# A change to a kernel

A Trainium2 kernel in Tile for eight cores. Each change is traced through the code before it is run; then its result is given, and at the end why.

## The inputs

From the reference program:

~~~python
D_MODEL = 2048
BATCH = 1
SEQ = 256
DEPTH = 1
CHUNK = 64
HEAD_DIM = 64
D_SSD = D_MODEL
D_RWKV = D_MODEL
D_MIX = D_SSD + D_RWKV
SSD_HEADS = D_SSD // HEAD_DIM
SSD_GROUPS = 4
SSD_HPG = SSD_HEADS // SSD_GROUPS
SSD_STATE = 128
CONV_WIDTH = 4
D_XBC = D_SSD + 2 * SSD_GROUPS * SSD_STATE
RWKV_HEADS = D_RWKV // HEAD_DIM
DECAY_LORA = 96
AAA_LORA = 96
GATE_LORA = 256
D_RWKV_IN = 3 * D_RWKV + DECAY_LORA + AAA_LORA + GATE_LORA
D_IN = D_SSD + D_XBC + SSD_HEADS + D_RWKV_IN
D_FF = -(-8 * D_MODEL // (3 * 256)) * 256
RMS_EPS = 1e-6
GATED_NORM_EPS = 1e-5
GN_EPS = 64e-5
kernel_name = "hymba_style_ssd_rwkv7_hybrid_block"
_first_inputs = setup_float32
_narrow_inputs = setup_float32
~~~

The reference program's inputs, by name, type and shape, before any split over the cores:

~~~text
x: bfloat16 [1, 256, 2048]
norm1_g: bfloat16 [1, 2048]
w_in: bfloat16 [1, 2048, 11744]
ssd_conv_w: bfloat16 [1, 4, 3072]
ssd_conv_b: bfloat16 [1, 3072]
ssd_dt_bias: bfloat16 [1, 32]
ssd_A_log: bfloat16 [1, 32]
ssd_D: bfloat16 [1, 32]
ssd_norm_g: bfloat16 [1, 2048]
rwkv_mu: bfloat16 [1, 6592]
rwkv_w0: bfloat16 [1, 2048]
rwkv_w2: bfloat16 [1, 96, 2048]
rwkv_a0: bfloat16 [1, 2048]
rwkv_a2: bfloat16 [1, 96, 2048]
rwkv_g2: bfloat16 [1, 256, 2048]
rwkv_k_k: bfloat16 [1, 2048]
rwkv_k_a: bfloat16 [1, 2048]
rwkv_r_k: bfloat16 [1, 2048]
rwkv_gn_w: bfloat16 [1, 2048]
rwkv_gn_b: bfloat16 [1, 2048]
w_out: bfloat16 [1, 4096, 2048]
norm2_g: bfloat16 [1, 2048]
w_gate: bfloat16 [1, 2048, 5632]
w_up: bfloat16 [1, 2048, 5632]
w_down: bfloat16 [1, 5632, 2048]
norm_f_g: bfloat16 [2048]
~~~

## The kernel

This version passes the check below. Parts that the changes do not touch are left out, as marked.

~~~python
import numpy as np
import ml_dtypes
import concourse.bass as bass
import concourse.tile as tile
from concourse import mybir
F32 = mybir.dt.float32
BF = mybir.dt.bfloat16
AF = mybir.ActivationFunctionType
OP = mybir.AluOpType
AX = mybir.AxisListType
GROUPS = [list(range(8))]
ALL8 = ("core_a", "core_b", "hbm")
D = 2048
O_Z, O_XS, O_B, O_C, O_DT = 0, 2048, 4096, 4608, 5120
O_R = 5152
O_K, O_V, O_L = O_R + 2048, O_R + 4096, O_R + 6144
DC = 0.6065306597126334
PR_G1, PR_MU, PR_MUL = 0, 8, 11
PR_W0, PR_A0, PR_KK, PR_KA, PR_RK, PR_CBX, PR_CWX, PR_CBB, PR_CWB, PR_SNG = 0, 1, 2, 3, 4, 5, 6, 10, 11, 15
def input_shard_spec():
    s8 = (None, ALL8)
    return {
        "ssd_dt_bias": s8, "ssd_A_log": s8, "ssd_D": s8, "ssd_norm_g": s8,
        "rwkv_w0": s8, "rwkv_a0": s8, "rwkv_k_k": s8, "rwkv_k_a": s8, "rwkv_r_k": s8,
        "rwkv_gn_w": s8, "rwkv_gn_b": s8,
        "rwkv_w2": (None, None, ALL8), "rwkv_a2": (None, None, ALL8), "rwkv_g2": (None, None, ALL8),
        "w_gate": (None, None, ALL8), "w_up": (None, None, ALL8), "w_down": (None, ALL8, None),
    }
# ... lines 29 to 31 left out
    def add(name, a):
        off[name] = (sum(c.shape[1] for c in cols), a.shape[1])
        cols.append(a.astype(np.float32))
# ... lines 35 to 51 left out
def kernel(tc, ins, outs):
    nc = tc.nc
    out = outs[0]
    V, S, G, T, SP = nc.vector, nc.scalar, nc.gpsimd, nc.tensor, nc.sync
# ... lines 56 to 65 left out
    with ExitStack() as es:
# ... lines 67 to 74 left out
        def psA(name, shape=(128, 512), dt=F32):
            return pA.tile(list(shape), dt, name=name, tag="a")
        def psB(name, shape=(128, 512), dt=F32):
            return pB.tile(list(shape), dt, name=name, tag="b")
        def st(name, shape, dt=BF):
            return wp.tile(list(shape), dt, name=name)
        def st0(name, shape, dt=BF):
            return p0.tile(list(shape), dt, name=name)
        def stt(tag, name, shape, dt=BF, bufs=2):
            return wp.tile(list(shape), dt, name=name, tag=tag, bufs=bufs)
        def wtile(name, shape, off, dt=BF):
            return wt.tile(list(shape), dt, name=name, offset=off)
        O_WL, O_X, O_XT = 49152, 49152 + 2304, 49152 + 2304 + 8192
        O_LOR, O_CS = O_XT + 8192, O_XT + 12288
        def after(a, b):
            tc.add_manual_dep(a.ins, b.ins.name, mybir.DependencyInfo(mybir.DependencyClass.Sync, mybir.DependencyReason.DATA), reason="pace")
        x = ins["x"]
        x_sb = wtile("x_sb", [128, 2, D], O_X)
        xT = wtile("xT", [128, 16, 256], O_XT)
# ... lines 94 to 104 left out
        S.dma_start(out=cst[:, 0:130], in_=c_dram[:, 0:130])
        S.dma_start(out=prow[PR_G1:PR_G1 + 8, :], in_=ins["norm1_g"][0, :].rearrange("(r c) -> r c", c=256))
        def C(name):
            o, n = coff[name]
            return cst[:, o:o + n]
        ident = C("ident")
        pid = SP.partition_id()
        grp = pid // 2
# ... lines 113 to 120 left out
        def wload(name, base):
            t = wtile(name, [128, 16, 256], len(wreg) * 8192)
            wreg[name] = t
            ds = []
            for q in range(2):
                ds.append(SP.dma_start(out=t[:, q * 8:(q + 1) * 8, :], in_=w_in[:, q * 8:(q + 1) * 8, bass.ds(pid * 256 + base, 256)]))
            return t, ds
        wK, _ = wload("wK", O_K)
        wR, _ = wload("wR", O_R)
        G.dma_start(out=small[64:68, 0:1], in_=ins["ssd_dt_bias"][0, :].unsqueeze(1))
        G.dma_start(out=small[64:68, 1:2], in_=ins["ssd_A_log"][0, :].unsqueeze(1))
        for r, n in ((PR_W0, "rwkv_w0"), (PR_A0, "rwkv_a0"), (PR_KK, "rwkv_k_k"), (PR_KA, "rwkv_k_a"), (PR_RK, "rwkv_r_k")):
            G.dma_start(out=prow2[r:r + 1, :], in_=ins[n][:, :])
# ... lines 134 to 150 left out
        V.memset(nh[:], -0.5)
        def rsqrt(dst, src, scale, eps, n, behind=None):
            ts = V.tensor_scalar(dst, src, scale, eps, op0=OP.mult, op1=OP.add)
            if behind is not None:
                after(ts, behind)
            return G.tensor_tensor(dst, dst, nh[:, 0:n], op=OP.pow)
# ... lines 157 to 160 left out
        u = x_sb
        xj = xT[:].rearrange("p a b -> p (a b)")
        HD = D // 2
        S.activation(xj[:, 0:HD], x_sb[:, 0, 0:HD], AF.Square, accum_out=ss[:, 0, 0:1])
        V.tensor_tensor_reduce(out=xj[:, HD:D], in0=x_sb[:, 0, HD:], in1=x_sb[:, 0, HD:], scale=1.0, scalar=0.0,
                               op0=OP.mult, op1=OP.add, accum_out=ss[:, 0, 1:2])
        S.activation(xj[:, D:2 * D], x_sb[:, 1, :], AF.Square, accum_out=ss[:, 1, 0:1])
        V.tensor_tensor(sc[:, 0:1], ss[:, 0, 0:1], ss[:, 0, 1:2], op=OP.add)
        pow0 = rsqrt(rs[:, 0:1], sc[:, 0:1], 1.0 / D, 1e-6, 1)
        def gset(dst, val):
            after(G.memset(dst, val), pow0)
        pcp = psB("pcp", [128, 2, 32], BF)
        for i in range(2):
            T.transpose(pcp[:, i, :], prow[:, i * 128:(i + 1) * 128], ident[0:32, 0:32])
        pca = st("pca", [128, 2, 32], F32)
        V.tensor_copy(pca[:], pcp[:])
        pda = st("pda", [128, 2, 4], F32)
        V.tensor_scalar(pda[:], pca[:, :, PR_MU:PR_MU + 4], -1.0, 1.0, op0=OP.mult, op1=OP.add)
        for tt in range(2):
            tps = []
            for hf in range(2):
                us_ = u[:, tt, hf * HD:(hf + 1) * HD], x_sb[:, tt, hf * HD:(hf + 1) * HD]
                if tt and hf:
                    S.activation(*us_, AF.Copy, scale=rs[:, tt:tt + 1])
                else:
                    ul = V.tensor_scalar(*us_, rs[:, tt:tt + 1], None, op0=OP.mult)
                tp = psA("tp", [128, 8, 128], BF)
                for k in range(8):
                    T.transpose(tp[:, k, :], u[:, tt, (hf * 8 + k) * 128:(hf * 8 + k + 1) * 128], ident)
                tps.append(tp)
            if tt == 0:
                rsqrt(rs[:, 1:2], ss[:, 1, 0:1], 1.0 / D, 1e-6, 1, ul)
            for hf in range(2):
                tp = tps[hf]
                for q in range(2):
                    r0 = PR_G1 + hf * 4
                    na = 0 if q == 0 or tt == 0 else 4
                    for k in range(na):
                        S.activation(xT[:, hf * 8 + 1 + 2 * k, tt * 128:(tt + 1) * 128], tp[:, 1 + 2 * k, :], AF.Copy, scale=pca[:, 1, r0 + k:r0 + k + 1])
                    if na < 4:
                        b0 = q + 2 * na
                        V.tensor_tensor(
                            xT[:, hf * 8 + b0:hf * 8 + 8:2, tt * 128:(tt + 1) * 128], tp[:, b0:8:2, :],
                            pca[:, q, r0 + na:r0 + 4].unsqueeze(2).to_broadcast([128, 4 - na, 128]), op=OP.mult)
        def proj(ps, w, c0, m=128, ks=range(16)):
            for k in ks:
                T.matmul(ps[0:m, :], w[:, k, c0:c0 + m], xT[:, k, :], start=(k == 0), stop=(k == 15))
        def shift_gen(name, w, row, r, pss=None):
            a = stt("sha", name + "_a", [128, 2, 256])
            b = stt("shb", name + "_b", [128, 2, 257])
            V.memset(b[:, :, 0:1], 0.0)
            for i in range(2):
                if pss:
                    ps = pss[i]
                else:
                    ps = psA(name + "ps", [128, 256])
                    proj(ps, w, i * 128, ks=range(8))
                    yield
                    proj(ps, w, i * 128, ks=range(8, 16))
                S.activation(a[:, i, :], ps[:], AF.Copy, scale=pda[:, i, row:row + 1])
                V.tensor_scalar(b[:, i, 1:257], ps[:], pca[:, i, PR_MU + row:PR_MU + row + 1], None, op0=OP.mult)
                V.tensor_tensor(r[:, i, :], a[:, i, :], b[:, i, 0:256], op=OP.add)
                yield
        psL = psA("psL", [128, 256])
        psK = [psA("k0ps", [128, 256]) for _ in range(2)]
        lk = ((psL, wL, 0, 68), (psK[0], wK, 0, 128), (psK[1], wK, 128, 128))
        for tt, b in ((0, 0), (0, 1), (1, 0), (0, 2), (1, 1), (1, 2)):
            ps, w, c0, m = lk[b]
            cols = slice(tt * 128, tt * 128 + 128)
            for k in range(16):
                T.matmul(ps[0:m, cols], w[:, k, c0:c0 + m], xT[:, k, cols], start=(k == 0), stop=(k == 15))
        lb = st("lb", [64, 257])
        V.memset(lb[:, 0:1], 0.0)
# ... lines 234 to 254 left out
        def P(i, r):
            return pc[:, i, r:r + 1]
        pcp = psB("pcp2", [128, 2, 32], BF)
        for i in range(2):
            tr = T.transpose(pcp[:, i, :], prow2[:, i * 128:(i + 1) * 128], ident[0:32, 0:32])
            if i == 0:
                after(tr, lo_done)
# ... lines 262 to 270 left out
        for tt in range(2):
# ... lines 272 to 277 left out
        for t in (tw, ad, sg):
            gset(t[64:128], 0.0)
        got_lora = S.activation(tw[0:64], lor[:, 5:7, :], AF.Tanh)
        V.tensor_copy(ad[0:64], lor[:, 4:6, :])
        late = []
        def ld(dst, src, paced=None):
            d = SP.dma_start(out=dst, in_=src)
            late.append(d)
            after(d, lo_done)
            return d
# ... lines 288 to 294 left out
        def rowb(name, src):
            t = st(name, [128, 256])
            ld(t[:], src.partition_broadcast(128))
            return t
        gnw = rowb("gnw", ins["rwkv_gn_w"][0, :])
        gnb = rowb("gnb", ins["rwkv_gn_b"][0, :])
        wZ, zd = wload("wZ", O_Z)
        Dr = st("Dr", [128, 4])
        ld(Dr[:], ins["ssd_D"][0, :].partition_broadcast(128))
# ... lines 304 to 315 left out
        def ldb(dst, src):
            d = SP.dma_start(out=dst, in_=src)
            after(d, big[-2])
            big.append(d)
        wO = st0("wO", [128, 4, D])
        wg = ins["w_gate"][0].rearrange("(k p) c -> p k c", p=128)
# ... lines 322 to 324 left out
        def load_gu(q, j, dep=None):
            w = (wg, wu)[j]
            t = wtile("wF%d%d" % (q, j), [128, 8, 704], (q * 2 + j) * 11264)
            wGU.append(t)
            for s in range(2):
                ldb(t[:, s * 4:s * 4 + 4, :], w[:, q * 8 + s * 4:q * 8 + s * 4 + 4, :])
                if dep is not None:
                    after(big[-1], dep)
        def load_down(dep):
            wD.extend(wtile("wD%d" % j, [128, D], O_XT + (j - 4) * 4096) for j in (4, 5))
            G.memset(wD[5][64:128, :], 0.0)
            for j in range(6):
                n = 128 if j < 5 else 64
                ldb(wD[j][0:n, :], ins["w_down"][0][j * 128:j * 128 + n, :])
                after(big[-1], dep)
# ... lines 340 to 342 left out
        next(gR)
        pcp = psB("pcp3", [128, 2, 32], BF)
        for i in range(2):
            tr = T.transpose(pcp[:, i, :], prow3[:, i * 128:(i + 1) * 128], ident[0:32, 0:32])
        V.tensor_copy(pc[:, :, 5:32], pcp[:, :, 5:32])
        V.tensor_scalar(hcb[:, :, 0:1], pc[:, :, PR_CBX:PR_CBX + 1], 0.5, None, op0=OP.mult)
        V.tensor_scalar(hcb[:, :, 1:2], pc[:, :, PR_CBB:PR_CBB + 1], 0.5, None, op0=OP.mult)
        dgs = {}
        def diagonals(cwr, i, eng):
            for j in range(4):
                dgs[cwr, i, j] = dg = stt("cvd", "cvd%d%d%d" % (cwr, i, j), [128, 128], bufs=9)
                eng.tensor_scalar(dg[:], ident, P(i, cwr + j), None, op0=OP.mult)
        thw = wtile("thw", [128, 2, 256], O_CS, F32)
        tha = st("tha", [128, 2, 256])
# ... lines 357 to 370 left out
        def halves(t, i):
            return t[:, i, :].rearrange("p (b c) -> p b c", b=2)
        for i in range(2):
            for j in range(2):
                T.matmul(pw[:, i, :], w2p[:, j, i * 128:(i + 1) * 128], tw[:, j, :], start=(j == 0), stop=(j == 1))
            S.activation(thw[:, i, :], pw[:, i, :], AF.Tanh, scale=0.5, bias=pd[:, i, 4:5])
            V.tensor_scalar(thw[:, i, :], thw[:, i, :], 0.5, 0.5, op0=OP.mult, op1=OP.add)
            V.tensor_tensor_scan(cs[:, i].rearrange("p b c -> p (b c)"), rst[:, 0:2, :].rearrange("p a b -> p (a b)"),
                                 thw[:, i, :], 0.0, op0=OP.mult, op1=OP.add)
        for i in range(2):
            for j in range(2):
                T.matmul(pa[:, i, :], a2p[:, j, i * 128:(i + 1) * 128], ad[:, j, :], start=(j == 0), stop=(j == 1))
            S.activation(tha[:, i, :], pa[:, i, :], AF.Tanh, scale=0.5, bias=pd[:, i, 5:6])
        for i in range(2):
            S.activation(Wc[:, i, :, 2:130], cs[:, i], AF.Exp, scale=-DC)
            V.scalar_tensor_tensor(bh[:, i, :], tha[:, i, :], 1.0, kkr[:, i, :], op0=OP.add, op1=OP.mult)
            S.activation(Wi[:, i], cs[:, i], AF.Exp, scale=DC)
            for e in range(2):
                sl = slice(e * 64, e * 64 + 64)
                V.tensor_tensor(arz[sl, 2 * i + e, :, 0, :], halves(kkr, i)[sl], Wc[sl, i, :, 1:129], op=OP.mult)
            V.scalar_tensor_tensor(halves(bh, i), halves(bh, i), -0.5, Wi[:, i], op0=OP.mult, op1=OP.mult)
        dcol_i = S.activation(dcol[:], cs[:, :, 0, 127], AF.Exp, scale=-DC)
        next(gR)
        next(gR, None)
        for r, i in ((PR_CWB, 0), (PR_CWX, 0), (PR_CWX, 1)):
            diagonals(r, i, G)
        def c4(t):
            return t[:].rearrange("p a (b c) -> p a b c", b=2)
        rk = st("rk", [128, 2, 256])
        def prep():
            for i in range(2):
                S.activation(kp[:, i, :], tha[:, i, :], AF.Identity, scale=pd[:, i, 6:7], bias=pd[:, i, 7:8])
            V.tensor_tensor(kp[:], kp[:], kk0[:], op=OP.mult)
            V.tensor_tensor(c4(kh), c4(kp), Wi[:], op=OP.mult)
            for e in range(2):
                sl = slice(e * 64, e * 64 + 64)
                V.tensor_tensor(arz[sl, e::2, :, 1, :], c4(rr)[sl], Wc[sl, :, :, 2:130], op=OP.mult)
            G.tensor_tensor(ar[:, :, 1, 0, :], c4(kkr)[:, :, 1], Wc[:, :, 1, 1:129], op=OP.mult)
            G.tensor_tensor(ar[:, :, 1, 1, :], c4(rr)[:, :, 1], Wc[:, :, 1, 2:130], op=OP.mult)
            after(S.activation(sg[0:64], lor[:, 0:4, :], AF.Tanh, scale=0.5), dcol_i)
        def bc4(name):
            return C(name).unsqueeze(1).to_broadcast([128, 4, 128])
        def ev(eng, dst, src):
            if eng is S:
                S.activation(dst, src, AF.Copy)
            else:
                V.tensor_copy(dst, src)
        Ak, Rk, Rb, P2, P2T, Mo2 = {}, {}, {}, {}, {}, {}
        def score(name, c, src, ar_):
            ps = psB(name, [128, 4, 128])
            for h in range(4):
                T.matmul(ps[:, h, :], src[:, h // 2, c * 128:c * 128 + 128], arz[:, h, c, ar_, :], start=True, stop=True)
            return ps
        def mm4(name, l, r):
            ps = psB(name, [128, 4, 128])
            for h in range(4):
                T.matmul(ps[:, h, :], l[:, h, :], r[:, h, :], start=True, stop=True)
            return ps
        def sb4(name):
            return stt("ch", name, [128, 4, 128], bufs=15)
        def mask_scores(slow, c, dst, ps, mask, scaled=False):
            if slow:
                for h in range(4):
                    if scaled:
                        S.activation(dst[:, h, :], ps[:, h, :], AF.Copy, scale=rn2[:, c, h:h + 1])
                if not scaled:
                    S.activation(dst[:], ps[:], AF.Copy)
                G.tensor_tensor(dst[:], dst[:], bc4(mask), op=OP.mult)
            elif scaled:
                for h in range(4):
                    V.scalar_tensor_tensor(dst[:, h, :], ps[:, h, :], rn2[:, c, h:h + 1], C(mask), op0=OP.mult, op1=OP.mult)
            else:
                V.tensor_tensor(dst[:], ps[:], bc4(mask), op=OP.mult)
        def rk_score(c, masked):
            pr_ = score("sR", c, kh, 1)
            Rk[c] = wtile("Rk%d" % c, [128, 4, 128], O_X + 5120 + c * 2048)
            masked(Rk[c], pr_, "u")
        def rb_score(c, masked):
            pb_ = score("sB", c, bh, 1)
            Rb[c] = st("Rb%d" % c, [128, 4, 128])
            masked(Rb[c], pb_, "u", True)
        def fast_masked(*a):
            mask_scores(False, 0, *a)
        def slow_masked(*a):
            mask_scores(True, 1, *a)
        def chain(c):
            slow = c == 1
            def copy(eng, dst, src):
                if slow or eng is S:
                    S.activation(dst, src, AF.Copy)
                else:
                    V.tensor_copy(dst, src)
            def masked(*a):
                mask_scores(slow, c, *a)
            def mm4add(name, l, r, q, dst):
                ps = psB(name, [128, 4, 128])
                for h in range(4):
                    T.matmul(ps[:, h, :], l[:, h, :], r[:, h, :], start=True, stop=not slow)
                    if slow:
                        T.matmul(ps[:, h, :], ident, q[:, h, :] if q else ident, start=False, stop=True)
                if slow:
                    S.activation(dst[:], ps[:], AF.Copy)
                else:
                    V.tensor_tensor(dst[:], ps[:], q[:] if q else bc4("ident"), op=OP.add)
            pm_ = score("sM", c, bh, 0)
            Mf = sb4("Mf%d" % c)
            for h in range(4):
                if h % 2 or slow:
                    S.activation(Mf[:, h, :], pm_[:, h, :], AF.Copy, scale=rn2[:, c, h:h + 1])
                else:
                    V.tensor_scalar(Mf[:, h, :], pm_[:, h, :], rn2[:, c, h:h + 1], None, op0=OP.mult)
# ... lines 482 to 486 left out
            masked(Ak[c], pk_, "su")
            pt_ = psB("sN", [128, 4, 128], BF)
            for h in range(4):
                T.transpose(pt_[:, h, :], M1[:, h, :], ident)
            N1 = sb4("Nd%d" % c)
            S.activation(N1[:], pt_[:], AF.Copy)
            (G if slow else V).tensor_tensor(Q1[:], M1[:], bc4("ident"), op=OP.add)
            Mo = []
            for lv, b in enumerate((16, 32, 64)):
                m = wtile("Mo%d_%d" % (c, lv), [128, 4, 128], O_WL + c * 1024) if lv == 0 else st("Mo%d_%d" % (c, lv), [128, 4, 128])
                gset(m[:], 0.0)
                for s0 in range(0, 128, 2 * b):
                    G.tensor_copy(m[s0:s0 + b, :, s0 + b:s0 + 2 * b], Mf[s0:s0 + b, :, s0 + b:s0 + 2 * b])
                Mo.append(m)
            Mo2[c] = Mo[2]
            yield
# ... lines 503 to 518 left out
            PT = sb4("PT0_%d" % c)
# ... lines 520 to 525 left out
            for lv in range(2):
                z = mm4("z1", Mo[lv], PT)
                ZT = sb4("ZT%d_%d" % (lv, c))
                copy(S, ZT[:], z[:])
                yield
                if lv == 0:
                    PTn = sb4("PT%d_%d" % (lv + 1, c))
                    mm4add("z3", Pc, ZT, PT, PTn)
                    PT = PTn
# ... lines 535 to 538 left out
            P2[c] = Pc
        def tokmajor(name, src, tt, scale=None):
            tp = psA(name + "p", [128, 4, 64], BF)
            for i in range(2):
                T.transpose(tp[:, 2 * i:2 * i + 2, :], src[:, i, tt * 128:(tt + 1) * 128], ident)
            d = st(name, [128, 4, 64])
            if scale is None:
                S.activation(d[:], tp[:], AF.Copy)
            else:
                V.tensor_tensor(d[:], tp[:], scale.unsqueeze(2).to_broadcast([128, 4, 64]), op=OP.mult)
            return d
        vt, kt, bt, A1, A2 = {}, {}, {}, {}, {}
        bon = st("bon", [128, 2, 4], F32)
        def rwkv_side():
# ... lines 553 to 558 left out
            yield
            pbn = psA("pbn", [128, 2, 4])
            for tt in range(2):
                for i in range(2):
# ... lines 563 to 567 left out
            for tt in range(2):
                pg = psA("pg", [128, 256])
                for j in range(4):
                    T.matmul(pg[:], sg[:, 3 - j, tt * 128:(tt + 1) * 128], g2p[:, j, :], start=(j == 0), stop=(j == 3))
                g_sb = st("g_sb%d" % tt, [128, 256])
                S.activation(g_sb[:], pg[:], AF.Copy)
                gsb[tt] = g_sb
                yield
        gsb = {}
        def gates():
            for tt in range(2):
                g_sb = gsb[tt]
                a1, a2 = st("a1_%d" % tt, [128, 256]), st("a2_%d" % tt, [128, 4, 64])
                after(G.tensor_tensor(a1[:], g_sb[:], gnw[:], op=OP.mult), conv_done[0])
                after(G.tensor_tensor(a2[:], vt[tt][:], bon[:, tt, :].unsqueeze(2).to_broadcast([128, 4, 64]), op=OP.mult), conv_done[0])
                a2f = a2[:].rearrange("p a b -> p (a b)")
                G.tensor_tensor(a2f, a2f, gnb[:], op=OP.add)
                G.tensor_tensor(a2f, a2f, g_sb[:], op=OP.mult)
                A1[tt], A2[tt] = a1, a2
# ... lines 587 to 590 left out
        def conv_proj(name, w, i, cwr, box):
            ps = psA(name + "ps", [128, 256])
            proj(ps, w, i * 128, ks=range(8))
            yield
            proj(ps, w, i * 128, ks=range(8, 16))
            e = stt("cve", name + "_e", [128, 260])
            V.memset(e[:, 0:4], 0.0)
            S.activation(e[:, 4:260], ps[:], AF.Copy)
            box.append((name, i, e, cwr))
            yield
        conv_done = []
        def conv_silu(box, hc, res):
            name, i, e, cwr = box.pop(0)
            pcv = psA(name + "cv", [128, 256])
            for j in range(4):
                T.matmul(pcv[:], dgs[cwr, i, j][:], e[:, 1 + j:257 + j], start=(j == 0), stop=(j == 3))
            th, hx = stt("cvt", name + "_t", [128, 256]), stt("cvh", name + "_h", [128, 256])
            S.activation(th[:], pcv[:], AF.Tanh, scale=0.5, bias=hcb[:, i, hc:hc + 1])
            S.activation(hx[:], pcv[:], AF.Identity, scale=0.5, bias=hcb[:, i, hc:hc + 1])
            yield
            o = st(name, [128, 256])
            conv_done[:] = [V.scalar_tensor_tensor(o[:], th[:], 1.0, hx[:], op0=OP.add, op1=OP.mult)]
            res.append(o)
        dtas = [st("dta", [128, 256])]
        def softplus():
# ... lines 616 to 623 left out
            G.tensor_copy(dtt[96:100, :], adt[64:68, :])
            dta = dtas[0]
            gset(dta[:], 0.0)
            G.tensor_copy(dta[64:68, :], adt[64:68, :])
            G.tensor_tensor(adt[64:68, :], adt[64:68, :], dta[64:68, :], op=OP.subtract)
            G.tensor_copy(dta[96:100, :], dta[64:68, :])
            G.tensor_copy(dta[64:68, :], adt[64:68, :])
            G.tensor_tensor(dta[32:36, :], adt[64:68, :], dta[64:68, :], op=OP.subtract)
        dcl = st("dcl", [128, 2, 2, 4], F32)
        def dt_columns():
            for tt in range(2):
                tp = psA("dtp", [128, 128])
                T.transpose(tp[:], dtt[:, tt * 128:(tt + 1) * 128], c32[:, 0:128])
                V.tensor_copy(dcl[:, tt, 0, :], tp[:, 64:68])
                V.tensor_scalar(dcl[:, tt, 1, :], tp[:, 96:100], -1.0, None, op0=OP.mult)
        def ssd():
            box = []
            yield from conv_proj("BC", wBC, 0, PR_CWB, box)
            bc = []
            xg = conv_proj("xs0", wX, 0, PR_CWX, box)
            next(xg)
            yield
            yield from conv_silu(box, 1, bc)
            mine = bc[0]
            bcr = wtile("bcr", [128, 8, 256], O_CS)
            with tc.collective(replica_groups=GROUPS, shared_outs=[bcr[:]], sems=1, stream="bc") as cc:
                (sem,) = cc.sems
                inc = cc.remote_dma_broadcast_einops(bcr[:], mine[:], remote_sem=sem, repeat="R p f -> S p R f")
                cc.wait_inc(sem, inc, acquire=[bcr[:]])
            BC = wtile("BC2", [128, 2, 256], O_LOR)
            bcl = SP.dma_start(out=BC[:], in_=bcr[:, bass.ds(grp * 2, 2), :])
            for j in range(4):
                o = (0, 128, 2048, 2176)[j]
                ldb(wO[:, j, :], ins["w_out"][0][bass.ds(pid * 256 + o, 128), :])
            Bc, Cc = BC[:, 0, :], BC[:, 1, :]
            yield
            yield from xg
            yield from conv_proj("xs1", wX, 1, PR_CWX, box)
            xs = []
            yield from conv_silu(box, 0, xs)
            yield
            yield from conv_silu(box, 0, xs)
            Dd = [st("Dd%d" % i, [128, 128]) for i in range(2)]
            for h in range(4):
                after(G.tensor_scalar(Dd[h // 2][:, (h % 2) * 64:(h % 2) * 64 + 64], ident[:, (h % 2) * 64:(h % 2) * 64 + 64], Dr[:, h:h + 1], None, op0=OP.mult), conv_done[0])
            CB = []
            for tt in range(2):
                n = 256 - tt * 128
                ps = psA("cbp", [128, n])
                T.matmul(ps[:], Bc[:, tt * 128:(tt + 1) * 128], Cc[:, tt * 128:256], start=True, stop=True)
                cbt = st("cb%d" % tt, [128, n])
                S.activation(cbt[:], ps[:], AF.Copy)
                CB.append(cbt)
            Ms = []
            dta = dtas[0]
            for tt in range(2):
                n = 256 - tt * 128
                m = st("ssm%d" % tt, [128, 4, n])
                for h in range(4):
                    ps = psA("lps", [128, n])
                    T.matmul(ps[:], C("sel%d" % h), dta[:, tt * 128:256], start=True, stop=False)
                    T.matmul(ps[:, 0:128], ident, C("neg"), start=False, stop=True)
                    S.activation(m[:, h, :], ps[:], AF.Exp, bias=dcl[:, tt, 1, h:h + 1])
                    if h == 1:
                        yield
                Ms.append(m)
                yield
            for tt in range(2):
                n = 256 - tt * 128
                V.tensor_tensor(Ms[tt][:], Ms[tt][:], CB[tt][:].unsqueeze(1).to_broadcast([128, 4, n]), op=OP.mult)
            yield
            zz = st("zz", [128, 2, 256])
            Xd = []
            for tt in range(2):
                ps = psA("zps", [128, 256])
                for k in range(8):
                    T.matmul(ps[:], xT[:, k, tt * 128:(tt + 1) * 128], wZ[:, k, :], start=(k == 0), stop=False)
                yield
                for k in range(8, 16):
                    T.matmul(ps[:], xT[:, k, tt * 128:(tt + 1) * 128], wZ[:, k, :], start=False, stop=(k == 15))
                yield
                th, hz = stt("cvt", "zt%d" % tt, [128, 256]), stt("cvh", "zh%d" % tt, [128, 256])
                S.activation(th[:], ps[:], AF.Tanh, scale=0.5)
                S.activation(hz[:], ps[:], AF.Copy, scale=0.5)
                tp = psA("xtp", [128, 4, 64], BF)
                for i in range(2):
                    T.transpose(tp[:, 2 * i:2 * i + 2, :], xs[i][:, tt * 128:(tt + 1) * 128], ident)
                yield
                V.scalar_tensor_tensor(zz[:, tt, :], th[:], 1.0, hz[:], op0=OP.add, op1=OP.mult)
                xd = st("xd%d" % tt, [128, 4, 64])
                V.tensor_tensor(xd[:], tp[:], dcl[:, tt, 0, :].unsqueeze(2).to_broadcast([128, 4, 64]), op=OP.mult)
                Xd.append(xd)
                yield
            load_gu(0, 0, bcl)
            load_gu(0, 1)
            load_gu(1, 0)
            sq = st("sq", [128, 2], F32)
            for lt in range(2):
                ps = psA("yps", [128, 4, 64])
                for i in range(2):
                    T.matmul(ps[:, 2 * i:2 * i + 2, :], xs[i][:, lt * 128:(lt + 1) * 128], Dd[i][:], start=True, stop=False)
                    for h in (2 * i, 2 * i + 1):
                        for tt in range(lt + 1):
                            o = (lt - tt) * 128
                            T.matmul(ps[:, h, :], Ms[tt][:, h, o:o + 128], Xd[tt][:, h, :], start=False, stop=(tt == lt and h == 2 * i + 1))
                V.tensor_tensor(yz[:, lt, :], ps[:].rearrange("p a b -> p (a b)"), zz[:, lt, :], op=OP.mult)
                S.activation(junk[:, 0:256], yz[:, lt, :], AF.Square, accum_out=sq[:, lt:lt + 1])
                yield
            sqr = st("sqr", [128, 8, 2], F32)
            with tc.collective(replica_groups=GROUPS, shared_outs=[sqr[:]], sems=1, stream="sq") as cc:
                (sem,) = cc.sems
                inc = cc.remote_dma_broadcast_einops(sqr[:], sq[:], remote_sem=sem, repeat="R p f -> S p R f")
                cc.wait_inc(sem, inc, acquire=[sqr[:]])
            yield
            sqm = st("sqm", [128, 2, 8], F32)
            got = V.tensor_tensor(sqm[:], sqr[:].rearrange("p r t -> p t r"), pmask[:].unsqueeze(1).to_broadcast([128, 2, 8]), op=OP.mult)
            V.tensor_reduce(srs[:], sqm[:], axis=AX.X, op=OP.add)
            rsqrt(srs[:], srs[:], 1.0, 1e-5, 2)
            load_gu(1, 1, got)
            yield
            for tt in range(2):
                V.tensor_scalar(yz[:, tt, :], yz[:, tt, :], srs[:, tt:tt + 1], None, op0=OP.mult)
            ssd_out(0)
            yield
            ssd_out(1)
            yield
        def to_yT(k0, src, tt):
            tp = psB("ytp", [128, 2, 128], BF)
            for i in range(2):
                T.transpose(tp[:, i, :], src[:, i * 128:(i + 1) * 128], ident)
            S.activation(yT[:, k0:k0 + 2, tt * 128:(tt + 1) * 128], tp[:], AF.Copy)
        def ssd_out(tt):
            tp = psB("ytp", [128, 2, 128], BF)
            for i in range(2):
                T.transpose(tp[:, i, :], yz[:, tt, i * 128:(i + 1) * 128], ident)
            for i in range(2):
                S.activation(yT[:, i, tt * 128:(tt + 1) * 128], tp[:, i, :], AF.Copy, scale=P(i, PR_SNG))
        Sb = st("Sb", [128, 2, 128])
        def mm4n(ps, l, r, start=True, stop=True):
            for h in range(4):
                T.matmul(ps[:, h, :], l[:, h, :], r[:, h, :], start=start, stop=stop)
        def chunk_out(c):
            ps = psB("rhs", [128, 4, 64])
            for i in range(2):
                if c:
                    T.matmul(ps[:, 2 * i:2 * i + 2, :], ar[:, i, c, 0, :], Sb[:, i, :], start=True, stop=False)
                for h in (2 * i, 2 * i + 1):
                    T.matmul(ps[:, h, :], Ak[c][:, h, :], vt[c][:, h, :], start=(c == 0), stop=(c == 0 or h == 2 * i + 1))
            rh = st("rh%d" % c, [128, 4, 64])
            S.activation(rh[:], ps[:], AF.Copy)
            yield
            w = st("w%d" % c, [128, 4, 64])
# ... lines 776 to 790 left out
            for i in range(2):
                if c:
                    T.matmul(py[:, 2 * i:2 * i + 2, :], ar[:, i, c, 1, :], Sb[:, i, :], start=True, stop=False)
                for h in (2 * i, 2 * i + 1):
                    T.matmul(py[:, h, :], Rk[c][:, h, :], vt[c][:, h, :], start=(c == 0), stop=False)
                    T.matmul(py[:, h, :], Rb[c][:, h, :], us[:, h, :], start=False, stop=(c == 0 or h == 2 * i + 1))
            yield
            mean = st("mean%d" % c, [128, 4], F32)
# ... lines 799 to 801 left out
            V.tensor_reduce(mean[:], py[:], axis=AX.X, op=OP.add)
            V.scalar_tensor_tensor(yc[:], mean[:].unsqueeze(2).to_broadcast([128, 4, 64]), -1.0 / 64, py[:], op0=OP.mult, op1=OP.add)
            V.tensor_tensor(y2[:], yc[:], yc[:], op=OP.mult)
            V.tensor_reduce(var[:], y2[:], axis=AX.X, op=OP.add)
# ... lines 806 to 808 left out
            if c == 0:
                pS = psB("pS", [128, 2, 128])
                for i in range(2):
                    hs = slice(2 * i, 2 * i + 2)
                    T.matmul(pS[:, i, :], kt[0][:, hs, :], vt[0][:, hs, :], start=True, stop=False)
                    T.matmul(pS[:, i, :], bt[0][:, hs, :], us[:, hs, :], start=False, stop=True)
            yield
            yo = w[:].rearrange("p a b -> p (a b)")
            V.tensor_tensor(yc[:], yc[:], var[:].unsqueeze(2).to_broadcast([128, 4, 64]), op=OP.mult)
            V.tensor_tensor(w[:], yc[:], A2[c][:], op=OP.add)
            to_yT(2, yo, c)
# ... lines 820 to 824 left out
        def run(*gens):
            for _ in gens[0]:
                for g in gens[1:]:
                    next(g, None)
        def drain(*gens):
            gens = list(gens)
            while gens:
                for g in list(gens):
                    if next(g, gens) is gens:
                        gens.remove(g)
        hres = st0("hres", [128, 2, 256], F32)
        def evac(dst, src, j):
            if j % 2:
                S.activation(dst, src, AF.Copy)
            else:
                V.tensor_copy(dst, src)
        def scatter(tag, piece, part, rec):
            for q in range(2):
                for j in (2 * q, 2 * q + 1):
                    piece(j, part[:, j * 512:(j + 1) * 512])
                    yield
                cols = slice(q * 1024, q * 1024 + 1024)
                with tc.collective(replica_groups=GROUPS, shared_outs=[rec[q][:]], sems=1, stream="rs%s%d" % (tag, q)) as cc:
                    (sem,) = cc.sems
                    inc = cc.remote_dma_broadcast_einops(rec[q][:], part[:, cols], remote_sem=sem, rearrange="R (S a) f -> S (R a) f")
                    cc.wait_inc(sem, inc, acquire=[rec[q][:]])
            yield
        def row_sum(rec, res):
            ps = psB("rps", [128, 256])
            res.append(ps)
            for cg in range(8):
                if cg == 4:
                    yield
                T.matmul(ps[:], C("E%d" % cg), rec[cg // 4][:, (cg % 4) * 256:(cg % 4 + 1) * 256], start=(cg == 0), stop=(cg == 7))
        def norm(tag, h, gain, v):
            q = st0("q" + tag, [128, 1], F32)
            S.activation(junk[:, 0:256], h, AF.Square, accum_out=q[:])
            yield
            ps = psB("nps", [128, 1])
            T.matmul(ps[:], c32[:, 128:256], q[:], start=True, stop=True)
            r = st0("r" + tag, [128, 1], F32)
            rsqrt(r[:], ps[:], 1.0, 1e-6, 1)
            V.scalar_tensor_tensor(v[:], h, r[:], gain, op0=OP.mult, op1=OP.mult)
            yield
        def outproj(a, pss=None):
            def piece(j, dst):
                ps = pss[j] if pss else psB("ops", [128, 512])
                if not pss:
                    for k in (2, 3, 0, 1):
                        outmm(a, ps, j, k)
                if j == 3:
                    V.tensor_copy(dst[:, 0:256], ps[:, 0:256])
                    S.activation(dst[:, 256:512], ps[:, 256:512], AF.Copy)
                else:
                    evac(dst, ps[:], j)
            return piece
        def outmm(a, ps, j, k):
            T.matmul(ps[:], yT[:, k, a * 128:(a + 1) * 128], wO[:, k, j * 512:(j + 1) * 512], start=(k == 2), stop=(k == 1))
        vT, rBs = {}, {}
        def ex(a, part, rec, ev_, pss=None):
            if a == 0:
                pT = psB("pT", [128, 2, 8, 16])
                for j in range(2):
                    T.matmul(pT[:, j].rearrange("p c i -> p i c"), xo[:, a, j * 128:(j + 1) * 128], ident, start=(j == 0), stop=False)
            yield from scatter("o%d" % a, outproj(a, pss), part, rec)
            if a == 0:
                for cg in range(8):
                    for j in range(2):
                        o = (cg % 4) * 256 + j * 128
                        T.matmul(pT[:, j, cg, :], rec[cg // 4][:, o:o + 128], C("E0")[:, 0::8], start=False, stop=(cg == 7 and j == 1))
                    if cg == 3:
                        yield
                src = pT[:]
            else:
                res = []
                yield from row_sum(rec, res)
                hb = st("hb%d" % a, [128, 256])
                V.tensor_tensor(hb[:], res[0][:], xo[:, a, :], op=OP.add)
                yield
                tp = psB("vtp", [128, 2, 128], BF)
                for j in range(2):
                    T.transpose(tp[:, j, :], hb[:, j * 128:(j + 1) * 128], ident)
                src = tp[:].rearrange("p j (i c) -> p j c i", c=8)
            mine = st("vm%d" % a, [128, 8, 2, 16])
            V.tensor_tensor(mine[:].rearrange("p c j i -> p j c i"), src, gT[:].unsqueeze(3).to_broadcast([128, 2, 8, 16]), op=OP.mult)
            with tc.collective(replica_groups=GROUPS, shared_outs=[ev_[:]], sems=1, stream="ag%d" % a) as cc:
                (sem,) = cc.sems
                inc = cc.remote_dma_broadcast_einops(ev_[:], mine[:].rearrange("p c j i -> p (c j i)"), remote_sem=sem, repeat="R p f -> S p R f")
                cc.wait_inc(sem, inc, acquire=[ev_[:]])
            vT[a] = ev_
            yield
            if a == 0:
                res = []
                for _ in row_sum(rec, res):
                    pass
            V.tensor_tensor(hres[:, a, :], res[0][:], xo[:, a, :], op=OP.add)
            q, r = st0("qn%d" % a, [128, 1], F32), st0("rn%d" % a, [128, 1], F32)
            S.activation(junk[:, 0:256], hres[:, a, :], AF.Square, accum_out=q[:])
            yield
            ps = psB("nps", [128, 1])
            T.matmul(ps[:], c32[:, 128:256], q[:], start=True, stop=True)
            rsqrt(r[:], ps[:], 1.0, 1e-6, 1)
            yield
            rd, rrow = st0("rd%d" % a, [128, 16], F32), st0("rrow%d" % a, [128, 16], F32)
            V.tensor_scalar(rd[:], C("mask16"), r[:], None, op0=OP.mult)
            ps = psB("rbp", [128, 16])
            T.matmul(ps[:], c32[:, 256:384], rd[:], start=True, stop=True)
            V.tensor_copy(rrow[:], ps[:])
            rB = st0("rB%d" % a, [128, 8, 16], F32)
            with tc.collective(replica_groups=GROUPS, shared_outs=[rB[:]], sems=1, stream="rb%d" % a) as cc:
                (sem,) = cc.sems
                inc = cc.remote_dma_broadcast_einops(rB[:], rrow[:], remote_sem=sem, repeat="R p f -> S p R f")
                cc.wait_inc(sem, inc, acquire=[rB[:]])
            rBs[a] = rB[:].rearrange("p r i -> p (r i)")
            yield
        got_rB = []
        def ffn(a, act):
            e = vT[a][:].rearrange("p r (k i) -> p r k i", i=16)
            V.memset(act[64:128, 5, :], 0.0)
            def gu(ps, which, j):
                for k in range(16):
                    T.matmul(ps[:], wGU[(k // 8) * 2 + which][:, k % 8, j * 128:(j + 1) * 128], e[:, :, k, :], start=(k == 0), stop=(k == 15))
            for j in range(5):
                pg = psA("fg", [128, 128])
                gu(pg, 0, j)
                yield
                pu = psA("fu", [128, 128])
                gu(pu, 1, j)
                yield
                rB = rBs[a]
                gr, gs = (p0.tile([128, 128], dt, name="%s%d_%d" % (t, a, j), tag=t, bufs=2) for t, dt in (("gr", F32), ("gs", BF)))
                got_rB.append(V.tensor_tensor(gr[:], pg[:], rB, op=OP.mult))
                S.activation(gs[:], gr[:], AF.Silu)
                ur = p0.tile([128, 128], F32, name="ur%d_%d" % (a, j), tag="ur", bufs=2)
                V.tensor_tensor(ur[:], pu[:], rB, op=OP.mult)
                V.tensor_tensor(act[:, j, :], gs[:], ur[:], op=OP.mult)
            pg = psA("fg", [128, 128])
            for k in range(16):
                T.matmul(pg[:], wE[:, k, :], e[:, :, k, :], start=(k == 0), stop=(k == 15))
            gr, gs, us_ = (p0.tile([n, 128], dt, name="%s%d_5" % (t, a), tag=t, bufs=2) for t, dt, n in (("gr", F32, 128), ("gs", BF, 64), ("ur", F32, 64)))
# ... lines 965 to 969 left out
        def down(a, act, part, rec):
            def piece(j, dst):
                ps = psA("dps", [128, 512])
                for k in range(6):
                    T.matmul(ps[:], act[:, k, :], wD[k][:, j * 512:(j + 1) * 512], start=(k == 0), stop=(k == 5))
                if j == 3:
                    V.tensor_copy(dst[:, 0:256], ps[:, 0:256])
                    S.activation(dst[:, 256:512], ps[:, 256:512], AF.Copy)
                else:
                    evac(dst, ps[:], j)
# ... lines 980 to 984 left out
            y = st("y%d" % a, [128, 256])
            yield from norm("f%d" % a, hf[:], nf, y)
            fin = st("fin%d" % a, [128, 8, 256])
            o = out[0, a * 128:(a + 1) * 128, :].rearrange("(r i) (cg c) -> (i cg) r c", i=16, cg=8)
            for q in range(2):
                rows = slice(q * 64, q * 64 + 64)
                with tc.collective(replica_groups=GROUPS, shared_outs=[fin[rows]], sems=1, stream="fin%d%d" % (a, q)) as cc:
                    (sem,) = cc.sems
                    inc = cc.remote_dma_broadcast_einops(fin[rows], y[rows], remote_sem=sem, repeat="R p f -> S p R f")
                    cc.wait_inc(sem, inc, acquire=[fin[rows]])
            yield
            SP.dma_start(out=o[0:64], in_=fin[0:64])
            S.dma_start(out=o[64:128], in_=fin[64:128])
        f, side, c0, c1 = ssd(), rwkv_side(), chain(0), chain(1)
        next(gV)
        next(gV)
        next(c0)
        prep()
        softplus()
        next(gV)
        next(gV, None)
        next(f)
        next(f)
        es.enter_context(tc.manual_schedule(engines={mybir.EngineType.PE, mybir.EngineType.DVE, mybir.EngineType.Activation}))
        def second():
            yield from c1
            yield from chunk_out(1)
        def step(g, n=1):
            for _ in range(n):
                next(g, None)
        o0, sec = chunk_out(0), second()
        gT = st0("gT", [128, 2, 8])
        def gains():
            pn2 = psB("pn2", [128, 512])
            T.matmul(pn2[:], C("cgsel"), nrow[:], start=True, stop=True)
            S.activation(n2f[:], pn2[:], AF.Copy)
            tp = psB("gtp", [128, 2, 8], BF)
            for j in range(2):
                T.transpose(tp[:, j, :], nrow[0:8, j * 128:(j + 1) * 128], ident[0:8, 0:8])
            V.tensor_copy(gT[:], tp[:])
        step(c0)
        dt_columns()
        step(f)
        step(c0)
        step(f)
        step(sec)
        step(side)
        step(f)
        step(c0)
        step(side)
        step(f)
        step(sec)
        step(c0)
        rk_score(0, fast_masked)
        gains()
        step(side)
        step(f)
        step(c0)
        step(f)
        step(f)
        step(c0)
        rk_score(1, slow_masked)
        step(side)
        step(f)
        step(c0)
        step(f)
        step(side)
        gates()
        step(sec)
        step(f)
        step(c0)
        step(f)
        rb_score(0, fast_masked)
        step(c0, 2)
        step(f)
        step(o0)
        step(f)
        step(o0)
        step(f)
        step(f)
        step(o0)
        step(f)
        step(f)
        step(o0)
        step(f)
        step(f)
        step(o0)
        rb_score(1, slow_masked)
        step(f)
        step(f)
        step(f)
        step(f, 3)
        step(o0)
        step(sec)
        step(o0)
        step(sec)
        step(f)
        step(o0)
        step(f)
        pss = [psA("ops", [128, 512]) for _ in range(4)]
        for j in range(4):
            for k in (2, 3):
                outmm(0, pss[j], j, k)
        for j in range(4):
            for k in (0, 1):
                outmm(0, pss[j], j, k)
        part0 = wtile("part0", [128, D], 45056)
        rec0 = [wtile("rec0_%d" % q, [128, 1024], O_LOR + q * 2048) for q in range(2)]
        ev0 = wtile("ev0", [128, 8, 256], O_CS)
        e0 = ex(0, part0, rec0, ev0, pss)
        step(e0, 5)
        step(sec)
        step(o0, 2)
        step(sec)
        step(f)
        step(sec, 3)
        step(e0, 3)
        step(sec)
        act0 = wtile("act0", [128, 6, 128], O_X + 4096)
        wE = wtile("wE", [128, 16, 128], O_X)
        for q in range(2):
            for j in range(2):
                G.tensor_copy(wE[:, q * 8:q * 8 + 8, j * 64:j * 64 + 64], wGU[q * 2 + j][:, :, 640:704])
        f0 = ffn(0, act0)
        step(f0)
        step(e0)
        step(f0)
        step(e0)
        step(f0)
        load_down(got_rB[0])
        for _ in sec:
            step(f0)
        mix_pool.__exit__(None, None, None)
        wp = es.enter_context(tc.sbuf_pool(name="late", bufs=1, reuse_waits="tile"))
        def bufs(tag):
            return st("part" + tag, [128, D]), [st("rec%s_%d" % (tag, q), [128, 1024]) for q in range(2)]
        ev1 = st("ev1", [128, 8, 256])
        e1 = ex(1, *bufs("o1"), ev1)
        act1 = st("act1", [128, 6, 128])
        step(e1, 4)
        for _ in f0:
            pass
        step(e1)
        d0 = down(0, act0, *bufs("d0"))
        step(d0)
        step(e1, 2)
        step(d0)
        step(e1)
        step(d0, 2)
        step(e1)
        f1 = ffn(1, act1)
        step(f1)
        step(d0)
        step(e1)
        step(f1)
        step(e1)
        for _ in f1:
            step(d0)
# ... lines 1143 to 1145 left out
~~~

## The check

Each version is built for the chip and then run in the instruction-level simulator with its race detector on. The run must end, and the outputs must be finite and agree with the reference within bounds. A version can fail by a data race, a semaphore race, a deadlock, NaN or inf, wrong values, a read of memory that it has not written, or a refusal by the build. The simulator fills memory that was never written with NaN and refuses most reads of bytes that still belong to an earlier tile. Tile gives a tile its slot at its first write; tiles of one tag take their slots in the order in which the code first writes them, while other ready work may be reordered; a deadlock over slots is found when the kernel is built. The race detector takes semaphore waits and drains, with what follows from them, as order. Queue order serves between TensorE's matmuls and transposes, except in the row-tile case below; on another engine it does not order a compute instruction's write after an earlier compute instruction's read, whatever the distance. It also counts as data races, when nothing orders them, two engines on one PSUM bank and 32-partition quadrant, reads included; two matmuls from different row tiles of one tiling mode into one bank and quadrant; and two Pool instructions in which different Q7 cores both read or both write the same 16 partitions, the cores being counted from each operand's start partition. A wait on an engine's compute instruction covers its earlier compute instructions. Most reads of SBUF or PSUM bytes last written under another tensor's name are refused, padding included.

## Change 1, to the kernel above

~~~diff
--- before.py
+++ after.py
@@ -666,6 +666,29 @@
             Dd = [st("Dd%d" % i, [128, 128]) for i in range(2)]
             for h in range(4):
                 after(G.tensor_scalar(Dd[h // 2][:, (h % 2) * 64:(h % 2) * 64 + 64], ident[:, (h % 2) * 64:(h % 2) * 64 + 64], Dr[:, h:h + 1], None, op0=OP.mult), conv_done[0])
+            yield
+            zz = st("zz", [128, 2, 256])
+            Xd = []
+            for tt in range(2):
+                ps = psA("zps", [128, 256])
+                for k in range(8):
+                    T.matmul(ps[:], xT[:, k, tt * 128:(tt + 1) * 128], wZ[:, k, :], start=(k == 0), stop=False)
+                yield
+                for k in range(8, 16):
+                    T.matmul(ps[:], xT[:, k, tt * 128:(tt + 1) * 128], wZ[:, k, :], start=False, stop=(k == 15))
+                yield
+                th, hz = stt("cvt", "zt%d" % tt, [128, 256]), stt("cvh", "zh%d" % tt, [128, 256])
+                S.activation(th[:], ps[:], AF.Tanh, scale=0.5)
+                S.activation(hz[:], ps[:], AF.Copy, scale=0.5)
+                tp = psA("xtp", [128, 4, 64], BF)
+                for i in range(2):
+                    T.transpose(tp[:, 2 * i:2 * i + 2, :], xs[i][:, tt * 128:(tt + 1) * 128], ident)
+                yield
+                V.scalar_tensor_tensor(zz[:, tt, :], th[:], 1.0, hz[:], op0=OP.add, op1=OP.mult)
+                xd = st("xd%d" % tt, [128, 4, 64])
+                V.tensor_tensor(xd[:], tp[:], dcl[:, tt, 0, :].unsqueeze(2).to_broadcast([128, 4, 64]), op=OP.mult)
+                Xd.append(xd)
+                yield
             CB = []
             for tt in range(2):
                 n = 256 - tt * 128
@@ -692,28 +715,6 @@
                 n = 256 - tt * 128
                 V.tensor_tensor(Ms[tt][:], Ms[tt][:], CB[tt][:].unsqueeze(1).to_broadcast([128, 4, n]), op=OP.mult)
             yield
-            zz = st("zz", [128, 2, 256])
-            Xd = []
-            for tt in range(2):
-                ps = psA("zps", [128, 256])
-                for k in range(8):
-                    T.matmul(ps[:], xT[:, k, tt * 128:(tt + 1) * 128], wZ[:, k, :], start=(k == 0), stop=False)
-                yield
-                for k in range(8, 16):
-                    T.matmul(ps[:], xT[:, k, tt * 128:(tt + 1) * 128], wZ[:, k, :], start=False, stop=(k == 15))
-                yield
-                th, hz = stt("cvt", "zt%d" % tt, [128, 256]), stt("cvh", "zh%d" % tt, [128, 256])
-                S.activation(th[:], ps[:], AF.Tanh, scale=0.5)
-                S.activation(hz[:], ps[:], AF.Copy, scale=0.5)
-                tp = psA("xtp", [128, 4, 64], BF)
-                for i in range(2):
-                    T.transpose(tp[:, 2 * i:2 * i + 2, :], xs[i][:, tt * 128:(tt + 1) * 128], ident)
-                yield
-                V.scalar_tensor_tensor(zz[:, tt, :], th[:], 1.0, hz[:], op0=OP.add, op1=OP.mult)
-                xd = st("xd%d" % tt, [128, 4, 64])
-                V.tensor_tensor(xd[:], tp[:], dcl[:, tt, 0, :].unsqueeze(2).to_broadcast([128, 4, 64]), op=OP.mult)
-                Xd.append(xd)
-                yield
             load_gu(0, 0, bcl)
             load_gu(0, 1)
             load_gu(1, 0)
@@ -1027,58 +1028,52 @@
         step(f)
         step(c0)
         step(f)
-        step(sec)
-        step(side)
         step(f)
         step(c0)
         step(side)
         step(f)
-        step(sec)
         step(c0)
         rk_score(0, fast_masked)
-        gains()
+        step(f)
+        step(c0)
         step(side)
         step(f)
         step(c0)
         step(f)
+        step(side)
         step(f)
         step(c0)
-        rk_score(1, slow_masked)
+        step(f)
         step(side)
         step(f)
         step(c0)
-        step(f)
         step(side)
         gates()
+        step(f)
+        step(c0, 2)
+        step(f)
+        step(o0)
+        step(f, 2)
+        step(o0)
+        step(f)
+        step(o0)
+        step(f)
+        step(o0)
+        step(f)
+        rb_score(0, fast_masked)
+        step(f)
+        step(f)
+        step(o0)
+        step(f, 4)
+        step(f, 3)
         step(sec)
-        step(f)
-        step(c0)
-        step(f)
-        rb_score(0, fast_masked)
-        step(c0, 2)
-        step(f)
-        step(o0)
-        step(f)
-        step(o0)
-        step(f)
-        step(f)
-        step(o0)
-        step(f)
-        step(f)
-        step(o0)
-        step(f)
-        step(f)
-        step(o0)
-        rb_score(1, slow_masked)
-        step(f)
-        step(f)
-        step(f)
-        step(f, 3)
         step(o0)
         step(sec)
         step(o0)
+        rk_score(1, slow_masked)
+        gains()
+        step(f)
         step(sec)
-        step(f)
         step(o0)
         step(f)
         pss = [psA("ops", [128, 512]) for _ in range(4)]
@@ -1094,6 +1089,7 @@
         e0 = ex(0, part0, rec0, ev0, pss)
         step(e0, 5)
         step(sec)
+        rb_score(1, slow_masked)
         step(o0, 2)
         step(sec)
         step(f)
~~~

### Trace

1. Hunks in order.
 - Hunk 1 (`ssd`): adds a `yield` after the `Dd` loop and puts the `zz`/`Xd` block there: PSUM tag "a" (`zps`, `xtp`), tags `cvt`/`cvh` (2 slots each), reads of `xT`, `wZ`, `xs`, `dcl`.
 - Hunk 2: removes that block after the `Ms` products.
 - Hunk 3 (schedule): removes two early `step(sec)`, moves one behind the `f` run, and moves `gains()`, `rk_score(1,...)`, `rb_score(0,...)`, `rb_score(1,...)` later.
 - Hunk 4: puts `rb_score(1, slow_masked)` after `step(e0, 5)` and a `step(sec)`.

2. Does `ssd` still reach `ssd_out(0)` before the out projection? Old yields: BC 1-2, third 3, silu 4, collective 5, xs0 6, xs1 7-8, silu 9, plain 10, silu 11, `lps` 12-15, `Ms` 16, `zz` 17-24, `yps` 25-26, `sqr` 27, `srs` 28, `ssd_out` 29-30. Two `next(f)` precede the manual schedule. Old steps up to `pss` are 27, total 29, which runs `ssd_out(0)`. The new generator has one more yield, so segment 30 is needed. New steps: 10 up to `gates()`, 11, 12, then 14, 15, 16, 17, 19, 23, 26, 27 and 28; total 30. The later single `step(f)` runs `ssd_out(1)`. This closes exactly.

3. The other counts. `c0`: ten steps both before and after, all ahead of the first `step(o0)`. `side`: five in both, the fifth directly before `gates()`, which reads `gsb[tt]`. `o0`: eight before `pss`, then two, unchanged. `sec`: old 11 before `for _ in sec:`, new 9 (3 before `pss`, then 1, 1, 3, 1). The loop runs two more trips, each with `step(f0)`; `next(g, None)` tolerates an exhausted generator, and the later `for _ in f0` then does nothing.

4. Is every moved read preceded by its writer? `dcl` is written in `dt_columns()`, before the first scheduled `step(f)`. `xs` has two entries by segment 12; the first `zz` matmuls (`tt` 0) run in 13 and 14, the first `xtp` transpose in 15. `wZ` was loaded before the schedule began. `Xd` and `zz` are first consumed in the `yps` loop, still later. `CB` reads `BC` from segment 5, now in 21.

5. Is `Rb[0]` available to `chunk_out(0)`? It is read in the `py` matmuls. The new call comes after four `o0` steps. Lines 776 to 790 are left out, so the segment number of `py` cannot be fixed. The printed tail has two yields between `py` and `to_yT(2, yo, c)`, and `to_yT` must have run by step 8. `py` is therefore at most step 6. Step 5 or 6 is served; an earlier one would fail as a missing dictionary entry. This stays a residual risk.

6. `Rk[1]` and `Rb[1]`: `second()` finishes `c1` before `chunk_out(1)`. `c0` has one `next` and ten steps planned to finish, so `c1` is of similar length, while `rk_score(1)` comes after two `sec` steps and `rb_score(1)` after four. Both precede the `py` of chunk 1. The chain body is partly left out.

7. Fixed offsets. `Rk1` occupies `O_X`+7168..8192. `act0` occupies +4096..5632 and `wE` +0..4096, so neither touches it. `act0` overlaps `Rk0` (+5120..6144), read in `o0` well before. `Mo1_0` lies at `O_WL`+1024..2048, and `part0` ends at 49152 = `O_WL`. `rec0` covers `BC2` at `O_LOR`, whose readers in `CB` are earlier. `load_gu(1, 1)` (bytes 33792 to 45056) still follows every `wZ` read, so Tile's waits order the overwrite.

8. Slots. `cvt`/`cvh` are written in the same sequence (silu, silu, `zt0`, `zt1`), each consumed a segment later, so two slots serve. Tag `ch` has 15: `c1` now starts after `c0` ends, which lowers overlap. Tag "a" must offer four banks for `pss`; beside `zps`, only `side`'s short tiles intervene and are drained. Tag "b" at `rb_score(1)`: `pT` is held, possibly `pS`, plus `pb_`, evacuated at once by four activations. The bank count is left out, but `sec` tiles lived beside `pT` before as well.

9. `gains()` moved: `gT` is first read in `ex(0)` at its sixth step, after the new place, and `gT` itself is allocated before. `gates()` passes `conv_done[0]` to `after`; at 12 segments it is the xs1 `scalar_tensor_tensor`, already issued, so no cycle arises. Its Pool work has no PSUM operand, consistent with the Trainium skill's PSUM page, which bars GpSimd from PSUM.

10. Does any PSUM accumulation break? `zps` groups begin with `start=(k == 0)`, and each live `psA` tile has its own bank, so another group's first matmul, which by the Trainium skill's PSUM page clears the bits of its own whole bank on the quadrants its output touches, does not touch the half-finished sum across the yield.

11. Weighing: the counts balance to the step and dependencies stay forward. The riskiest new access is `Rb[0]` in `py`, closed only as far as `to_yT` by step 8 allows; next is bank pressure in tag "b". The forecast is a pass.

Verdict before the run: it passes the check (chance of passing: 84 in 100).

### Result

The version passed the check.

## Why change 1 passed

A near version read memory that it had not written, or went out of bounds:

~~~text
concourse.bass_interp.WorkerFailure: Worker process crashed during simulation: 1 (exit code 1), 2 (exit code 1), 3 (exit code 1), 4 (exit code 1), 5 (exit code 1), 6 (exit code 1), 7 (exit code 1), 8 (exit code 1)
Worker 1 raised RuntimeError: Attempt to read data for sbuf tensor yT_553 (id: 91) accessed memory that's uninitialized
(The other workers' errors are in this exception's `raised`, and on stderr.)
~~~

From that version to this one:

~~~diff
--- before.py
+++ after.py
@@ -1054,18 +1054,16 @@
         step(f)
         step(o0)
+        step(f, 2)
+        step(o0)
+        step(f)
+        step(o0)
+        step(f)
+        step(o0)
+        step(f)
         rb_score(0, fast_masked)
         step(f)
         step(f)
         step(o0)
-        step(f)
-        step(f)
-        step(o0)
-        step(f)
-        step(f)
-        step(o0)
-        step(f)
-        step(f)
-        step(f)
-        step(o0)
+        step(f, 4)
         step(f, 3)
         step(sec)
~~~

The easiest thing to break was the count of `step(f)` calls. By the code, the added `yield` moves `ssd_out(0)` from segment 29 of `ssd` to segment 30, and Python order decides what is traced first. Two `next(f)` calls precede the schedule and 28 scheduled steps of `f` now run before `pss`, so segment 30 is reached. Then `ssd_out(0)` has written `yT[:, 0:2, 0:128]` before `outmm(0, pss[j], j, k)` with `k` in `(0, 1)` reads it.

The near version shows what that count prevents. Its hunk takes 12 `f` steps between the first `step(o0)` and `step(sec)`; this version takes 14, by `step(f, 2)`, five single steps, `step(f, 4)` and `step(f, 3)`. The near version therefore stands at segment 28 when it comes to `pss`, with the `sqr` exchange traced but neither the scaling of `yz` nor `ssd_out(0)`. Its message, "sbuf tensor yT_553 ... uninitialized", fits that. The read is likely the `k` 0 and 1 matmuls, because the `o0` count, which fills `k` 2 and 3, is the same in both. The rule, that unwritten memory may as a rule not be read, comes from the check and the message. `rb_score(0, fast_masked)` also moved, but it writes `Rb[0]`, not `yT`.

On a chip. No chip run of this version is shown, and a pass in the simulator leaves that open.

The trace in hindsight. Step 2 decided it, and its count of 30 is exact.

False words:
- Step 8, "(silu, silu, `zt0`, `zt1`)": `conv_silu` runs three times before `zt0`.
- Step 8, "only `side`'s short tiles intervene": all five `side` steps precede `gates()`, and the first `zps` comes at the eleventh scheduled `f` step, after it. The printed tiles of tag "a" that do intervene are `ssd`'s own `xtp`, `cbp`, `lps` and `yps`.
- Step 9, "at its sixth step": `scatter` has five yields and `cg == 3` a sixth, so `gT` is read in the seventh; still after `gains()`.

Step 3's claim that the last `for _ in f0` does nothing rested on an unseen length. Steps 5, 6 and 8 leaned on left-out lines; the pass settles that `Rb[0]` is in time and that the slots suffice.

To carry over. When a `yield` is added to a generator that is driven by a hand-written list of steps, recount the segments and the steps up to the first consumer outside the generator, here `outmm` reading `yT`.
